# A change to a kernel

A Trainium2 kernel in Tile for eight cores. Each change is traced through the code before it is run; then its result is given, and at the end why.

## The inputs

From the reference program:

~~~python
D_MODEL = 1024
BATCH = 1
SEQ = 512
DEPTH = 2
HEAD_DIM = 64
D_MIX = D_MODEL
DIFF_WIDTH = D_MIX // 2
DIFF_HEADS = DIFF_WIDTH // (2 * HEAD_DIM)
SWA_WIDTH = D_MIX - DIFF_WIDTH
SWA_HEADS = SWA_WIDTH // HEAD_DIM
SWA_KV_HEADS = 2
SWA_GROUP = SWA_HEADS // SWA_KV_HEADS
WINDOW = 128
BLOCK = 128
ROPE_THETA = 10000.0
D_FF = -(-8 * D_MODEL // (3 * 256)) * 256
EPS = 1e-6
NEG = -1e30
DQ_DIFF = DIFF_HEADS * 2 * HEAD_DIM
DK_DIFF = DIFF_HEADS * 2 * HEAD_DIM
DV_DIFF = DIFF_HEADS * 2 * HEAD_DIM
DQ_SWA = SWA_HEADS * HEAD_DIM
DK_SWA = SWA_KV_HEADS * HEAD_DIM
DV_SWA = SWA_KV_HEADS * HEAD_DIM
SPLITS = tuple(np.cumsum([DQ_DIFF, DK_DIFF, DV_DIFF, DQ_SWA, DK_SWA])[:].tolist())
D_IN_PROJ = DQ_DIFF + DK_DIFF + DV_DIFF + DQ_SWA + DK_SWA + DV_SWA
kernel_name = "hymba_diffattn_swa_sink_sandwich_adaln"
_drawn_inputs = setup_float32
def setup_float32(seed: int = 0) -> dict:
    key = jax.random.key(0)
    ks = jax.random.split(key, 20)
    f32 = jnp.float32
    nrm = lambda k, shape, s: jax.random.normal(k, shape, f32) * s
    gain = lambda k, shape: 1.0 + 0.02 * jax.random.normal(k, shape, f32)
    return {
        "x": nrm(ks[0], (BATCH, SEQ, D_MODEL), 1.0),
        "c": nrm(ks[1], (BATCH, D_MODEL), 1.0),
        "ada_w": nrm(ks[2], (DEPTH, D_MODEL, 6 * D_MODEL), 0.5 * D_MODEL ** -0.5),
        "ada_b": nrm(ks[3], (DEPTH, 6 * D_MODEL), 0.02),
        "g_mix_pre": gain(ks[4], (DEPTH, D_MODEL)),
        "g_mix_post": gain(ks[5], (DEPTH, D_MODEL)),
        "g_ffn_pre": gain(ks[6], (DEPTH, D_MODEL)),
        "g_ffn_post": gain(ks[7], (DEPTH, D_MODEL)),
        "w_in": nrm(ks[8], (DEPTH, D_MODEL, D_IN_PROJ), D_MODEL ** -0.5),
        "lambda_q1": nrm(ks[9], (DEPTH, HEAD_DIM), 0.1),
        "lambda_k1": nrm(ks[10], (DEPTH, HEAD_DIM), 0.1),
        "lambda_q2": nrm(ks[11], (DEPTH, HEAD_DIM), 0.1),
        "lambda_k2": nrm(ks[12], (DEPTH, HEAD_DIM), 0.1),
        "subln_g": gain(ks[13], (DEPTH, 2 * HEAD_DIM)),
        "sinks": nrm(ks[14], (DEPTH, SWA_HEADS), 0.5),
        "w_out": nrm(ks[15], (DEPTH, D_MIX, D_MODEL), D_MIX ** -0.5),
        "w_gate": nrm(ks[16], (DEPTH, D_MODEL, D_FF), D_MODEL ** -0.5),
        "w_up": nrm(ks[17], (DEPTH, D_MODEL, D_FF), D_MODEL ** -0.5),
        "w_down": nrm(ks[18], (DEPTH, D_FF, D_MODEL), D_FF ** -0.5),
    }
def setup_float32(seed=0):
    import zlib
    import numpy as np
    out = dict(_drawn_inputs(seed))
    spreads = {}
    factors = {'g_mix_pre': 6.206,
     'g_mix_post': 5.997,
     'g_ffn_pre': 5.162,
     'g_ffn_post': 6.918,
     'lambda_q1': 8.0,
     'lambda_k1': 3.756,
     'lambda_q2': 3.335,
     'lambda_k2': 2.902,
     'subln_g': 6.787,
     'sinks': 8.0}
    for name, (base, spread) in spreads.items():
        noise = np.random.default_rng([zlib.crc32(name.encode()), seed]).standard_normal(out[name].shape)
        drawn = base * np.exp(spread * noise) if base else spread * noise
        out[name] = __import__('jax').numpy.asarray(drawn.astype(out[name].dtype))
    for name, factor in factors.items():
        out[name] = (out[name] * factor).astype(out[name].dtype)
    return out
def setup_inputs():
    return {k: jnp.asarray(v).astype(jnp.bfloat16) for k, v in setup_float32(0).items()}
~~~

## The kernel

This version passes the check below. Parts that the changes do not touch are left out, as marked.

~~~python
import math
import ml_dtypes
import numpy as np
import concourse.bass as bass
import concourse.tile as tile
from concourse import mybir
BF = mybir.dt.bfloat16
F32 = mybir.dt.float32
F16 = mybir.dt.float16
F32R = mybir.dt.float32r
AF = mybir.ActivationFunctionType
ALU = mybir.AluOpType
AX = mybir.AxisListType
ET = mybir.EngineType
ALL = ("core_a", "core_b", "hbm")
GROUPS = [list(range(8))]
L = 2
D = 1024
NEG = 1e30
def input_shard_spec():
    return {
        "c": (None, ALL),
        "ada_w": (None, ALL, None),
        "sinks": (None, ("core_a", "core_b")),
        "w_gate": (None, None, ALL),
        "w_up": (None, None, ALL),
        "w_down": (None, ALL, None),
    }
def _tables():
# ... lines 30 to 54 left out
    p = np.arange(128) % 64
    k = np.arange(128)[None, :]
    for b in range(2):
        q = (32 * (p // 16) + 16 * b + p % 16)[:, None]
        msk[b, :, 0:128] = np.where(k <= q, NEG, 0.0)
        tri = np.where(k > q, NEG, 0.0)
        msk[b, :, 128:256] = tri
        msk[b, :, 640:768] = tri
    return rope.reshape(256, 1536), con.astype(bf), msk.reshape(256, 768).astype(bf)
def weave(main, side, lead=0, m=1, s=1):
    done = object()
    live = [True, True]
    def go(i, g, n):
        for _ in range(n):
            if live[i] and next(g, done) is done:
                live[i] = False
    go(0, main, lead)
    while any(live):
        go(0, main, m)
        go(1, side, s)
def drain(g):
    for _ in g:
        pass
def kernel(tc: tile.TileContext, ins: dict, outs: list) -> None:
    nc = tc.nc
    out = outs[0]
# ... lines 81 to 84 left out
    with (
        tc.sbuf_pool(name="wts", bufs=1) as wp,
        tc.sbuf_pool(name="per", bufs=1) as pp,
        tc.sbuf_pool(name="act", bufs=1) as ap,
        tc.psum_pool(name="ps", bufs=1) as psp,
        tc.manual_schedule(engines={ET.SP}),
    ):
        banks = {"m": 3, "a": 3, "o": 1, "c": 1}
        scratch = {"m": 4, "a": 2, "c": 3, "f": 3}
        def psum(tag, shape=(128, 512), dt=F32):
            return psp.tile(list(shape), dt, name="ps" + tag, tag="ps" + tag, bufs=banks[tag])
        def act(*a, **k):
            return nc.scalar.activation(*a, **k)
        def big(tag, shape, dt=F32):
            return ap.tile(shape, dt, name="big" + tag, tag="big" + tag, bufs=scratch[tag])
        cT = pp.tile([128, 1], BF, name="cT")
        nc.sync.dma_start(out=cT[:], in_=ins["c"][0, :].rearrange("(p o) -> p o", o=1))
        ada = [wp.tile([128, 6144], BF, name=f"ada{l}") for l in range(L)]
        nc.sync.dma_start(out=ada[0][:, 0:2048], in_=ins["ada_w"][0, :, 0:2048])
        con = pp.tile([128, 384], BF, name="con")
        nc.sync.dma_start(out=con[:], in_=con_d[:, :])
        pid_p = nc.gpsimd.partition_id()
        xrow = big("m", [64, 1024], BF)
        for f in range(2):
            nc.gpsimd.dma_start(
                out=xrow[32 * f : 32 * f + 32, :], in_=ins["x"][0, bass.ds(pid_p * 32 + 256 * f, 32), :]
            )
        pid = nc.sync.partition_id()
        rope = [pp.tile([128, 768], F32, name=f"rope{f}") for f in range(2)]
        msk = pp.tile([128, 768], BF, name="msk")
        lamv = pp.tile([128, 4, 2, 64], BF, name="lamv")
        sinkv = pp.tile([128, 2], BF, name="sinkv")
        scr16 = pp.tile([1, 1], F16, name="scr16")
        scr32 = pp.tile([1, 1], F32, name="scr32")
        def gate(src, dt=F16):
            nc.sync.dma_start(out=(scr16 if dt == F16 else scr32)[:], in_=src)
        wk = [wp.tile([128, 8, 256], BF, name=f"wk{l}") for l in range(L)]
        wq = [wp.tile([128, 8, 256], BF, name=f"wq{l}") for l in range(L)]
        wv = [wp.tile([128, 8, 192], BF, name=f"wv{l}") for l in range(L)]
        w_out, wg, wu, wd = [None] * L, [None] * L, [None] * L, [None] * L
        def load_cols(l, dst, c0, n):
            i = pid // 2 if n == 128 else pid // 4
            nc.sync.dma_start(out=dst, in_=ins["w_in"][l, :, bass.ds(i * n + c0, n)].rearrange("(k p) c -> p k c", p=128))
        def load_k(l):
            load_cols(l, wk[l][:, :, 0:128], 512, 128)
            load_cols(l, wk[l][:, :, 128:192], 2048, 64)
        def load_q(l):
            load_cols(l, wq[l][:, :, 0:128], 0, 128)
            load_cols(l, wq[l][:, :, 128:256], 1536, 128)
        def load_v(l):
            load_cols(l, wv[l][:, :, 0:128], 1024, 128)
            load_cols(l, wv[l][:, :, 128:192], 2176, 64)
        def load_rope(f):
            nc.sync.dma_start(out=rope[f][:], in_=rope_d[bass.ds((pid % 2) * 128, 128), 768 * f : 768 * f + 768])
        def load_wout(l):
            t = wp.tile([128, 8, 1024], BF, name=f"wout{l}", tag="wout")
            nc.sync.dma_start(out=t[:], in_=ins["w_out"][l].rearrange("(k p) d -> p k d", p=128))
            w_out[l] = t
        def load_one(l, nm, lst):
            t = wp.tile([128, 8, 352], BF, name=f"{nm}{l}")
            nc.sync.dma_start(out=t[:], in_=ins[nm][l].rearrange("(k p) f -> p k f", p=128))
            lst[l] = t
        def load_wd(l):
            t = wp.tile([128, 3, 1024], BF, name=f"wd{l}")
            nc.sync.dma_start(out=t[:, 0:2, :], in_=ins["w_down"][l, 0:256, :].rearrange("(k p) d -> p k d", p=128))
            nc.sync.dma_start(out=t[0:96, 2, :], in_=ins["w_down"][l, 256:352, :])
            wd[l] = t
        def load_small():
            nc.sync.dma_start(out=msk[:], in_=msk_d[bass.ds((pid % 2) * 128, 128), :])
            for i, nm in enumerate(["lambda_q1", "lambda_k1", "lambda_q2", "lambda_k2"]):
                nc.sync.dma_start(
                    out=lamv[:, i, :, :].rearrange("p l e -> p (l e)"),
                    in_=ins[nm][:, :].rearrange("l e -> (l e)").unsqueeze(0).to_broadcast([128, 128]),
                )
            for i in range(2):
                nc.sync.dma_start(
                    out=sinkv[64 * i : 64 * i + 64, :],
                    in_=ins["sinks"][:, i : i + 1].rearrange("l o -> o l").to_broadcast([64, 2]),
                )
# ... lines 164 to 167 left out
        rowsA = pp.tile([96, 128], BF, name="rowsA")
        nc.sync.dma_start(out=rowsA[:], in_=ins["ada_b"][:, :].rearrange("l (t p) -> (l t) p", p=128))
        rowsB = pp.tile([66, 128], BF, name="rowsB")
# ... lines 171 to 177 left out
        ones_d = pp.tile([128, 128], BF, name="ones_d")
        nc.vector.memset(ones_d[:], 1.0 / 1024)
        ones_e = pp.tile([128, 128], BF, name="ones_e")
        nc.vector.memset(ones_e[:], 1.0 / 128)
        epst = pp.tile([128, 1], F32, name="epst")
        nc.vector.memset(epst[:], 1e-6)
        lv = pp.tile([128, 2], F32, name="lv")
        nc.vector.memset(lv[:], 1.0)
        junk = pp.tile([128, 512], BF, name="junk")
        nc.vector.memset(junk[:], 0.0)
        def warm(n):
            ps = psum("m")
            for _ in range(n):
                nc.tensor.matmul(ps[:], lhsT=ones_d[:], rhs=junk[:], start=True, stop=True, skip_group_check=True)
        warm(7)
        qbs = [[pp.tile([128, 2, 2, 128], dt, name=f"qb{l}_{f}") for f in range(2)] for l, dt in enumerate((F32R, F16))]
        for f in range(2):
            nc.vector.memset(qbs[0][f][:].bitcast(F32), 0.0)
        def sigmoid(dst, src):
            act(dst, src, AF.Exp, scale=-1.0)
            act(dst, dst, AF.Ln, bias=1.0)
            act(dst, dst, AF.Exp, scale=-1.0)
        nc.scalar.preload_act_table_set("natural_log_exp_and_others")
        csig = pp.tile([128, 1], F32, name="csig")
        sigmoid(csig[:], cT[:])
        ca1 = pp.tile([128, 1], F32, name="ca1")
        nc.vector.tensor_tensor(ca1[:], csig[:], cT[:], op=ALU.mult)
        cact = pp.tile([128, 2], BF, name="cact")
        nc.vector.tensor_copy(cact[:, 0:1], ca1[:])
        nc.vector.tensor_tensor(cact[:, 1:2], ca1[:], cact[:, 0:1], op=ALU.subtract)
        class Mods:
            def __init__(self, l, t0, t1):
                self.l, self.t0, self.t1, self.n = l, t0, t1, t1 - t0
            def part(self):
                l, t0, t1, n = self.l, self.t0, self.t1, self.n
                ps = psum("o", (128, n, 2))
                for t in range(t0, t1):
                    nc.tensor.matmul(
                        ps[:, t - t0, :], lhsT=ada[l][:, 128 * t : 128 * t + 128], rhs=cact[:],
                        start=True, stop=True, skip_group_check=True,
                    )
                self.p = pp.tile([128, n], F32, name=f"mpart{l}_{t0}")
                nc.vector.tensor_reduce(self.p[:], ps[:], axis=AX.X, op=ALU.add)
            def alloc(self):
                self.all = pp.tile([128, 8, self.n], F32, name=f"mall{self.l}_{self.t0}")
            def gather(self):
                self.alloc()
                with tc.collective(replica_groups=GROUPS, shared_outs=[self.all[:]], sems=1) as cc:
                    inc = cc.remote_dma_broadcast_einops(
                        self.all[:], self.p[:], remote_sem=cc.sems[0], repeat="R p f -> S p R f"
                    )
                    cc.wait_inc(cc.sems[0], inc, acquire=[self.all[:]])
            def total(self):
                l, t0, t1 = self.l, self.t0, self.t1
                m = pp.tile([128, self.n], F32, name=f"mod{l}_{t0}")
                nc.vector.tensor_reduce(m[:], self.all[:].rearrange("p r n -> p n r"), axis=AX.X, op=ALU.add)
                nc.vector.tensor_tensor(m[:], m[:], bT[:, 48 * l + t0 : 48 * l + t1], op=ALU.add)
                return m
        def stats(sq, ones, n, tag="c"):
            ss = psum(tag, (128, n))
            nchunk = sq.shape[-1] // n
            for k in range(nchunk):
                nc.tensor.matmul(ss[:], lhsT=ones[:], rhs=sq[:, k * n : (k + 1) * n], start=(k == 0), stop=(k == nchunk - 1))
            return ss
        def rsqrt(ss, n):
            ln = ap.tile([128, n], F32, name="ln", tag=f"ln{n}", bufs=3)
            act(ln[:], ss[:], AF.Ln, bias=epst[:])
            rs = ap.tile([128, n], F32, name="rs", tag=f"rs{n}", bufs=3)
            act(rs[:], ln[:], AF.Exp, scale=-0.5)
            return rs
        def bc(t, n=32):
            return t.unsqueeze(2).to_broadcast([128, 8, n])
        def bcr(t, n=32):
            return t[:, None, :].to_broadcast([128, 8, n])
        def scale_vec(name, sc, g, plus1):
            t = pp.tile([128, 8], F32, name=name)
            nc.vector.scalar_tensor_tensor(
                t[:], in0=sc, scalar=(1.0 if plus1 else 0.0), in1=g, op0=ALU.add, op1=ALU.mult
            )
            return t
        def gtile(l, f, hl=0):
            return pp.tile([128, 8, 32, 8], F16, name=f"hq{l}{f}{hl}", tag=f"hq{f}{hl}")
# ... lines 260 to 273 left out
        vT = pp.tile([128, 162], F32, name="vT")
# ... lines 275 to 278 left out
        xT = pp.tile([128, 2, 8, 32], F32, name="xT")
        nc.vector.tensor_copy(xT[:].rearrange("p f k r -> p k f r"), psx[:].rearrange("p k (f r) -> p k f r", f=2))
        rs0 = rsqrt(stats(sq, ones_d, 64), 64)
        rotr = pp.tile([128, 128], F32R, name="rotr")
# ... lines 283 to 289 left out
        for f in range(2):
# ... lines 291 to 293 left out
            hi = ap.tile([128, 32, 8], F16, name="h2", bufs=5)
            kr = lambda t: t[:].rearrange("p r k -> p k r")
            nc.scalar.copy(kr(hi), xa[:])
            lo = ap.tile([128, 32, 8], F16, name="h2", bufs=5)
# ... lines 298 to 300 left out
        hin = [[[gtile(0, f, 0), gtile(0, f, 1)] for f in range(2)], [None, None]]
# ... lines 302 to 318 left out
        id16 = pp.tile([128, 128], BF, name="id16")
        nc.vector.tensor_scalar(id16[:], ident, 16.0, None, op0=ALU.mult)
        gsubs = pp.tile([128, 2], F32, name="gsubs")
        nsink = pp.tile([128, 2], F32, name="nsink")
        def small_vectors():
            lprod = big("m", [128, 2, 2, 64])
            nc.vector.tensor_tensor(lprod[:, 0], lamv[:, 0], lamv[:, 1], op=ALU.mult)
            nc.vector.tensor_tensor(lprod[:, 1], lamv[:, 2], lamv[:, 3], op=ALU.mult)
            lsum = pp.tile([128, 4], F32, name="lsum")
            nc.vector.tensor_reduce(lsum[:], lprod[:].rearrange("p a l e -> p (a l) e"), axis=AX.X, op=ALU.add)
            lexp = pp.tile([128, 4], F32, name="lexp")
            act(lexp[:], lsum[:], AF.Exp)
            nc.vector.tensor_tensor(lv[64:128, :], lexp[64:128, 2:4], lexp[64:128, 0:2], op=ALU.subtract)
            nc.vector.tensor_scalar(nsink[:], sinkv[:], -1.0, None, op0=ALU.mult)
            for l in range(L):
                li = 0.8 - 0.6 * math.exp(-0.3 * l)
                nc.vector.tensor_scalar(lv[64:128, l : l + 1], lv[64:128, l : l + 1], -li, None, op0=ALU.add)
                nc.vector.tensor_scalar(gsubs[:, l : l + 1], gsub[l], 1.0 - li, None, op0=ALU.mult)
        m0r, m1 = Mods(0, 16, 48), Mods(1, 0, 48)
        fw = [128, 128, 96]
        kT = [pp.tile([128, 2, 512], dt, name=f"kT{l}") for l, dt in enumerate((F32R, F16))]
        va = [pp.tile([128, 4, 256], F16, name=f"va{l}") for l in range(L)]
        def qkv(l, f):
            hs = hin[l][f]
            RT, MT = (F32R, F32) if l == 0 else (F16, F16)
            rotm = rotr[:] if l == 0 else rot
            rb = lambda a, n: rope[f][:, None, a : a + n].to_broadcast([128, 2, n])
            Kp = psum("m", (128, 2, 256))
            for i, hx in enumerate(hs):
                for u in range(2):
                    for k in range(8):
                        nc.tensor.matmul(
                            Kp[:, u], lhsT=wk[l][:, k, 128 * u : 128 * u + 128],
                            rhs=hx[:].rearrange("p r t k -> p (r t) k")[:, :, k],
                            start=(i == 0 and u == 0 and k == 0), stop=(i == len(hs) - 1 and k == 7), skip_group_check=True)
                    yield
            rk = big("m", [128, 2, 256], RT)
            nc.scalar.copy(rk[:], Kp[:])
            ak = big("m", [128, 2, 256], MT)
            nc.vector.tensor_tensor(ak[:], Kp[:], rb(0, 256), op=ALU.mult)
            Qp = psum("m", (128, 2, 128))
            Rk = None
            for i, hx in enumerate(hs):
                for u in range(2):
                    for k in range(8):
                        nc.tensor.matmul(
                            Qp[:, u].rearrange("p (r t) -> p r t", r=8), lhsT=wq[l][:, k, 128 * u : 128 * u + 128],
                            rhs=hx[:].rearrange("p r (b t) k -> p r b t k", b=2)[:, :, bass.ds(bq_t, 1), :, k],
                            start=(i == 0 and u == 0 and k == 0), stop=(i == len(hs) - 1 and k == 7), skip_group_check=True)
                    if Rk is None:
                        Rk = psum("m", (128, 2, 256))
                        nc.tensor.matmul(Rk[:], lhsT=rotm, rhs=rk[:], start=True, stop=True)
                        bk = big("m", [128, 2, 256], MT)
                        nc.vector.tensor_tensor(bk[:], Rk[:], rb(256, 256), op=ALU.mult)
                        nc.vector.tensor_tensor(kT[l][:, :, 256 * f : 256 * f + 256], ak[:], bk[:], op=ALU.add)
                    yield
            rq = big("m", [128, 2, 128], RT)
            nc.scalar.copy(rq[:], Qp[:])
            aq = big("m", [128, 2, 128], MT)
            nc.vector.tensor_tensor(aq[:], Qp[:], rb(512, 128), op=ALU.mult)
            Vp = psum("m", (128, 2, 192))
            for j in range(2):
                for k in range(8):
                    nc.tensor.matmul(Vp[:, j], lhsT=hs[0][:].rearrange("p r t k -> p (r t) k")[:, 128 * j : 128 * j + 128, k], rhs=wv[l][:, k, :],
                                     start=(j == 0 and k == 0), stop=(k == 7), skip_group_check=True)
                if j == 0:
                    Rq = psum("m", (128, 2, 128))
                    nc.tensor.matmul(Rq[:], lhsT=rotm, rhs=rq[:], start=True, stop=True)
                    bq = big("m", [128, 2, 128], MT)
                    nc.vector.tensor_tensor(bq[:], Rq[:], rb(640, 128), op=ALU.mult)
                    for i in range(2):
                        v = lambda t: t[64 * i : 64 * i + 64].rearrange("p u (j r) -> p u j r", j=2)
                        nc.vector.tensor_tensor(qbs[l][f][64 * i : 64 * i + 64, :, :, 64 * i : 64 * i + 64], v(aq), v(bq), op=ALU.add)
                    yield
            nc.scalar.copy(va[l][:, 2 * f : 2 * f + 2, 0:192], Vp[:])
            nc.scalar.copy(va[l][:, 2 * f : 2 * f + 2, 192:256], Vp[:, :, 128:192])
            yield
        m_swa = msk[:, 0:256]
        m_dif = msk[:, 256:768]
        tsw = {}
        class Unit:
            def __init__(self, l, unit, j, Od, Os):
                self.l, self.unit, self.j = l, unit, j
                self.i0 = 0 if unit == 0 else max(0, j - 1)
                self.nb = j + 1 - self.i0
                self.nk = 128 * self.nb
                self.o = (Od, Os)[unit][:, j % 2, :]
            def scores(self):
                l, u, j = self.l, self.unit, self.j
                self.S = psum("a", (128, self.nk))
                nc.tensor.matmul(self.S[:], lhsT=qbs[l][j // 2][:, u, j % 2, :],
                                 rhs=kT[l][:, u, 128 * self.i0 : 128 * j + 128], start=True, stop=True)
            def maxes(self):
                nk, l = self.nk, self.l
                self.nm = ap.tile([128, 1], F32, name="nm", bufs=8)
                if self.unit == 0:
                    t = big("a", [128, 512])
                    nc.vector.tensor_tensor_reduce(t[:, 0:nk], self.S[:], m_dif[:, 512 - nk : 512], 1.0, 3e38, ALU.add, ALU.min, accum_out=self.nm[:])
                    self.tin, self.ne = t[:, 0:nk], nk
                else:
                    t = tsw[l, self.j]
                    nc.vector.tensor_tensor_reduce(t[:, 256 - nk : 256], self.S[:], m_swa[:, 256 - nk : 256], 1.0, nsink[:, l : l + 1], ALU.add, ALU.min, accum_out=self.nm[:])
                    self.tin, self.ne = t[:, 256 - nk : 257], nk + 1
            def expo(self):
                self.P = ap.tile([128, 513], F16, name="P", bufs=3)
                self.sm = ap.tile([128, 1], F32, name="sm", bufs=8)
                act(self.P[:, 0 : self.ne], self.tin, AF.Exp, bias=self.nm[:], scale=-1.0, accum_out=self.sm[:])
            def recip(self):
                l = self.l
                rc = ap.tile([128, 1], F32, name="rc", bufs=8)
                nc.vector.reciprocal(rc[:], self.sm[:])
                self.dg = ap.tile([128, 128], F16, name="dg", bufs=3)
                if self.unit == 0:
                    nc.vector.tensor_scalar(self.dg[:, 0:64], sel64, rc[:], lv[:, l : l + 1], op0=ALU.mult, op1=ALU.mult)
                else:
                    nc.vector.tensor_scalar(self.dg[:], ident, rc[:], None, op0=ALU.mult)
            def transp(self):
                self.nq = nq = 64 if self.unit == 0 else 128
                self.PT = psum("a", (128, self.nb, nq))
                for b in range(self.nb):
                    nc.tensor.matmul(self.PT[:, b, :], lhsT=self.P[:, 128 * b : 128 * b + 128], rhs=self.dg[:, 0:nq], start=True, stop=True, skip_group_check=True)
            def evac(self):
                pt = ap.tile([128, 256], F16, name="pt", bufs=3)
                self.pt = pt[:, 0 : self.nb * self.nq].rearrange("p (b q) -> p b q", b=self.nb)
                nc.scalar.copy(self.pt, self.PT[:])
            def av(self):
                u = self.unit
                for b in range(self.nb):
                    nc.tensor.matmul(self.o, lhsT=va[self.l][:, self.i0 + b, 128 * u : 128 * u + 128], rhs=self.pt[:, b, :],
                                     start=(b == 0), stop=(b == self.nb - 1), skip_group_check=True)
        oas = {}
        rows = lambda t: t.rearrange("p j (s t) -> p (j s) t", t=16)
        rows4 = lambda t: t.rearrange("p j (s t) -> p j s t", t=16)
        def attn(l, f):
            O = psum("o", (128, 384))
            Od = O[:, 0:128].rearrange("p (j q) -> p j q", j=2)
            Os = O[:, 128:384].rearrange("p (j q) -> p j q", j=2)
            units = [Unit(l, u, 2 * f + j, Od, Os) for u in range(2) for j in range(2)]
            for j in range(2):
                t = pp.tile([128, 257], F32, name=f"tsw{2 * f + j}", tag=f"tsw{2 * f + j}")
                nc.vector.tensor_copy(t[:, 256:257], nsink[:, l : l + 1])
                tsw[l, 2 * f + j] = t
            n = 4
            for i in range(2):
                units[i].scores()
            units[0].maxes()
            units[0].expo()
            yield
            for i in range(n + 1):
                if i + 1 < n:
                    units[i + 1].maxes()
                    units[i + 1].expo()
                if i + 2 < n:
                    units[i + 2].scores()
                if i < n:
                    units[i].recip()
                    units[i].transp()
                    units[i].evac()
                yield
                if i >= 1:
                    units[i - 1].av()
                if i == 2:
                    sqc = ap.tile([128, 128], BF, name="sqc", bufs=2)
                    act(sqc[:], Od.rearrange("p j r -> p (j r)"), AF.Square)
                    tmp = ap.tile([128, 2, 64], F32, name="odg", bufs=2)
                    nc.vector.tensor_scalar(tmp[:], Od, gsubs[:, l : l + 1], None, op0=ALU.mult)
                if i == 3:
                    ss = stats(sqc, ones_e, 128, "a")
                    rs = rsqrt(ss, 128)
                    ost = ap.tile([128, 8, 2, 16], F16, name="ost", bufs=2)
                    nc.vector.tensor_tensor(ost[:, :, 0], rows(tmp[:]), rs[:].rearrange("p (r t) -> p r t", t=16), op=ALU.mult)
            for i in range(2):
                (nc.vector.tensor_copy, nc.scalar.copy)[i](
                    ost[64 * i : 64 * i + 64, :, 1].rearrange("p (j s) t -> p j s t", j=2), rows4(Os[64 * i : 64 * i + 64, :, 64 * i : 64 * i + 64]))
            oa = pp.tile([128, 8, 2, 16], F16, name=f"oa{f}", tag=f"oa{f}")
            with tc.collective(replica_groups=GROUPS, shared_outs=[oa[:]], sems=1) as cc:
                inc = cc.remote_dma_broadcast_einops(
                    oa[:].rearrange("p r u t -> p r (u t)"), ost[:].rearrange("p r u t -> p r (u t)"),
                    remote_sem=cc.sems[0], rearrange="R p S f -> S p R f")
                cc.wait_inc(cc.sems[0], inc, acquire=[oa[:]])
            oas[l, f] = oa
            yield
        def norm_add(x, y, gg, dst=None):
            w = y.shape[-1]
            sq = ap.tile([128, 8 * w], BF, name="sqh", tag=f"sqh{w}", bufs=3)
            act(sq[:], y[:].rearrange("p k r -> p (k r)"), AF.Square)
            t = big("c", [128, 8, w])
            nc.vector.tensor_tensor(t[:], y[:], bc(gg, w), op=ALU.mult)
            yield
            rs = rsqrt(stats(sq, ones_d, w), w)
            nc.vector.tensor_tensor(t[:], t[:], bcr(rs, w), op=ALU.mult)
            if dst is None:
                nc.vector.tensor_tensor(x, x, t[:], op=ALU.add)
            else:
                pairs = lambda a: a.rearrange("p k (q j) -> p k q j", j=2)
                nc.vector.tensor_tensor(dst.rearrange("p k (j q) -> p k q j", j=2), pairs(x), pairs(t[:]), op=ALU.add)
        def norm_mod(x, A, B, dst):
            sq = ap.tile([128, 256], BF, name="sqh", tag="sqh32", bufs=3)
            act(sq[:], x.rearrange("p k r -> p (k r)"), AF.Square)
            t = big("c", [128, 8, 32])
            nc.vector.tensor_tensor(t[:], x, bc(A), op=ALU.mult)
            yield
            rs = rsqrt(stats(sq, ones_d, 32), 32)
            nc.vector.tensor_tensor(t[:], t[:], bcr(rs), op=ALU.mult)
            nc.vector.tensor_tensor(dst, t[:], bc(B), op=ALU.add)
        def gather_h(dst, h2):
            with tc.collective(replica_groups=GROUPS, shared_outs=[dst[:]], sems=1) as cc:
                inc = cc.remote_dma_broadcast_einops(dst[:], h2[:], remote_sem=cc.sems[0], repeat="R p c f -> S p R c f")
                cc.wait_inc(cc.sems[0], inc, acquire=[dst[:]])
        mvec = {}
        has = {}
        def mixer_out(l, f):
            y = psum("c", (128, 8, 32))
            for dt in range(8):
                for kc in range(8):
                    u, t = kc // 4, kc % 4
                    nc.tensor.matmul(y[:, dt, :], lhsT=w_out[l][:, kc, 128 * dt : 128 * dt + 128],
                                     rhs=oas[l, f][:, 2 * t : 2 * t + 2, u],
                                     start=(kc == 0 and dt == 0), stop=(kc == 7), skip_group_check=True)
                if dt == 3:
                    yield
            v = mvec[l]
            yield from norm_add(xT[:, f], y, v["G1"])
            h2 = ap.tile([128, 8, 32], F16, name="h2", bufs=5)
            yield from norm_mod(xT[:, f], v["A2"], v["sh2"], h2[:])
            ha = pp.tile([128, 8, 8, 32], F16, name=f"ha{f}", tag=f"hq{f}0")
            gather_h(ha, h2)
            has[l, f] = ha
            yield
        yas = {}
        pieces = {(0, 0): [(0, 32)], (0, 1): [(0, 32)], (1, 0): [(0, 32)], (1, 1): [(0, 32)]}
        def ffn(l, f, mid=None):
            acts = [None] * 3
            for ft in (2, 0, 1):
                n = fw[ft]
                ps = psum("m", (128, 2, 256))
                for k in range(8):
                    for i, w in enumerate((wg[l], wu[l])):
                        nc.tensor.matmul(ps[0:n, i, :].rearrange("p (r t) -> p r t", r=8), lhsT=w[:, k, 128 * ft : 128 * ft + n],
                                         rhs=has[l, f][:, :, k, :], start=(k == 0 and i == 0), stop=(k == 7), skip_group_check=True)
                    if k == 3:
                        yield
                th = big("f", [128, 256])
                sigmoid(th[0:n], ps[0:n, 0, :])
                a1 = big("f", [128, 256])
                nc.vector.tensor_tensor(a1[0:n], th[0:n], ps[0:n, 0, :], op=ALU.mult)
                a2 = ap.tile([128, 256], F16, name="a2", bufs=6)
                nc.vector.scalar_tensor_tensor(a2[0:n], in0=a1[0:n], scalar=1.0 / 16, in1=ps[0:n, 1, :], op0=ALU.mult, op1=ALU.mult)
                acts[ft] = a2
                yield
            if mid is not None:
                mid()
            yst = ap.tile([128, 8, 8, 32], F16, name=f"yst{f}", tag=f"yst{f}")
            for d in range(4):
                yp = psum("m", (128, 2, 256))
                for ft in (2, 0, 1):
                    for i2 in range(2):
                        dt = 2 * d + i2
                        nc.tensor.matmul(yp[:, i2, :], lhsT=wd[l][0 : fw[ft], ft, 128 * dt : 128 * dt + 128],
                                         rhs=acts[ft][0 : fw[ft], :], start=(ft == 2 and i2 == 0), stop=(ft == 1), skip_group_check=True)
                eng = nc.vector.tensor_copy if d % 2 == 0 else nc.scalar.copy
                eng(yst[:, :, 2 * d : 2 * d + 2, :].rearrange("p s c r -> p c s r"), yp[:].rearrange("p c (s r) -> p c s r", s=8))
                if d < 3:
                    yield
            ya = pp.tile([128, 8, 8, 32], F16, name=f"ya{f}", tag=f"hq{f}1")
            with tc.collective(replica_groups=GROUPS, shared_outs=[ya[:]], sems=1) as cc:
                inc = cc.remote_dma_broadcast_einops(ya[:], yst[:], remote_sem=cc.sems[0], rearrange="R p S c f -> S p R c f")
                cc.wait_inc(cc.sems[0], inc, acquire=[ya[:]])
            yas[l, f] = ya
            yield
        def reduce_y(l, f):
            y = psum("c", (128, 8, 32))
            for r in range(8):
                nc.tensor.matmul(y[:], lhsT=id16[:], rhs=yas[l, f][:, r], start=(r == 0), stop=(r == 7))
            return y
        def ffn_out_a(f):
            y = reduce_y(0, f)
            yield from norm_add(xT[:, f], y, mvec[0]["G2"])
        def ffn_out_b(f):
            h2 = ap.tile([128, 32, 8], F16, name="h2", bufs=5)
            yield from norm_mod(xT[:, f], mvec[1]["A1"], mvec[1]["sh1"], h2[:].rearrange("p r k -> p k r"))
            t = gtile(1, f)
            gather_h(t, h2)
            hin[1][f] = [t]
            yield
        def last(f):
            y = reduce_y(1, f)
            xo = ap.tile([128, 8, 32], BF, name="xo", bufs=2)
            yield from norm_add(xT[:, f], y, mvec[1]["G2"], dst=xo[:])
            yield
            pso = psum("c", (32, 1024), BF)
            for k in range(8):
                nc.tensor.transpose(pso[:, 128 * k : 128 * k + 128], xo[:, k, :], ident)
            orow = big("c", [32, 1024], BF)
            nc.vector.tensor_copy(orow[:, 0:640], pso[:, 0:640])
            nc.scalar.copy(orow[:, 640:1024], pso[:, 640:1024])
            fin = pp.tile([128, 2, 1024], BF, name=f"fin{f}", tag=f"hq{f}1")
            with tc.collective(replica_groups=GROUPS, shared_outs=[fin[:]], sems=1) as cc:
                inc = cc.remote_dma_broadcast_einops(fin[:], orow[:], remote_sem=cc.sems[0], repeat="R (j p) f -> S (R p) j f", sizes=dict(p=16, S=8))
                cc.wait_inc(cc.sems[0], inc, acquire=[fin[:]])
            nc.sync.dma_start(out=out[0, 256 * f : 256 * f + 256, :].rearrange("(q j) d -> q j d", j=2), in_=fin[:])
            yield
        def vectors(l):
            if l == 0:
                t, o = m0r.total(), 0
                mvec[0] = {}
            else:
                t, o = m1.total(), 16
                mvec[1] = dict(sh1=t[:, 0:8], A1=scale_vec("A1_1", t[:, 8:16], gT[0][1], True))
            gt1, sh2, sc2, gt2 = (t[:, o + 8 * i : o + 8 * i + 8] for i in range(4))
            mvec[l].update(
                G1=scale_vec(f"G1_{l}", gt1, gT[1][l], False), A2=scale_vec(f"A2_{l}", sc2, gT[2][l], True),
                sh2=sh2, G2=scale_vec(f"G2_{l}", gt2, gT[3][l], False))
        def chain(*gs):
            for g in gs:
                yield from g
        drain(qkv(0, 0))
        small_vectors()
        drain(attn(0, 0))
        m0r.part()
        m0r.gather()
        vectors(0)
        gate(oas[0, 0][0:1, 0, 0, 0:1])
        load_one(0, "w_gate", wg)
        load_one(0, "w_up", wu)
        load_wd(0)
        drain(mixer_out(0, 0))
        drain(qkv(0, 1))
        drain(attn(0, 1))
        drain(mixer_out(0, 1))
        gate(has[0, 0][0:1, 0, 0, 0:1])
        nc.sync.dma_start(out=ada[1][:], in_=ins["ada_w"][1])
        drain(ffn(0, 0))
        drain(ffn_out_a(0))
        gate(yas[0, 0][0:1, 0, 0, 0:1])
        load_k(1)
        load_q(1)
        load_v(1)
        nc.gpsimd.tensor_copy(wk[1][:, :, 192:256], wk[1][:, :, 128:192])
        m1.part()
        m1.gather()
        vectors(1)
        drain(ffn_out_b(0))
        drain(ffn(0, 1))
        drain(ffn_out_a(1))
        drain(ffn_out_b(1))
        gate(yas[0, 1][0:1, 0, 0, 0:1])
        load_wout(1)
        drain(qkv(1, 0))
        drain(attn(1, 0))
        gate(hin[1][1][0][0:1, 0, 0, 0:1])
        load_one(1, "w_gate", wg)
        load_one(1, "w_up", wu)
        load_wd(1)
        drain(mixer_out(1, 0))
        drain(qkv(1, 1))
        drain(attn(1, 1))
        drain(mixer_out(1, 1))
        drain(ffn(1, 0))
        drain(last(0))
        drain(ffn(1, 1))
        drain(last(1))
~~~

## The check

Each version is built for the chip and then run in the instruction-level simulator with its race detector on. The run must end, and the outputs must be finite and agree with the reference within bounds. A version can fail by a data race, a semaphore race, a deadlock, NaN or inf, wrong values, a read of memory that it has not written, or a refusal by the build. The simulator fills memory that was never written with NaN and refuses most reads of bytes that still belong to an earlier tile. Tile gives a tile its slot at its first write; tiles of one tag take their slots in the order in which the code first writes them, while other ready work may be reordered; a deadlock over slots is found when the kernel is built.

## Change 1, to the kernel above

~~~diff
--- before.py
+++ after.py
@@ -61,20 +61,32 @@
         msk[b, :, 128:256] = tri
         msk[b, :, 640:768] = tri
     return rope.reshape(256, 1536), con.astype(bf), msk.reshape(256, 768).astype(bf)
-def weave(main, side, lead=0, m=1, s=1):
-    done = object()
-    live = [True, True]
-    def go(i, g, n):
-        for _ in range(n):
-            if live[i] and next(g, done) is done:
-                live[i] = False
-    go(0, main, lead)
-    while any(live):
-        go(0, main, m)
-        go(1, side, s)
-def drain(g):
-    for _ in g:
-        pass
+def emit(stages):
+    t, done, gens, ready = 0.0, {}, {}, {}
+    todo = list(stages)
+    while todo:
+        best = None
+        for st in todo:
+            name, fn, needs = st
+            if name not in ready:
+                if not all(n in done for n in needs):
+                    continue
+                ready[name] = max([done[n] for n in needs], default=0.0)
+                gens[name] = fn()
+            if ready[name] <= t:
+                best = st
+                break
+        if best is None:
+            t = min(ready[st[0]] for st in todo if st[0] in ready)
+            continue
+        name = best[0]
+        try:
+            pe, lat = next(gens[name])
+            t += pe
+            ready[name] = t + lat
+        except StopIteration:
+            done[name] = ready[name]
+            todo.remove(best)
 def kernel(tc: tile.TileContext, ins: dict, outs: list) -> None:
     nc = tc.nc
     out = outs[0]
@@ -87,7 +99,7 @@
         tc.sbuf_pool(name="per", bufs=1) as pp,
         tc.sbuf_pool(name="act", bufs=1) as ap,
         tc.psum_pool(name="ps", bufs=1) as psp,
-        tc.manual_schedule(engines={ET.SP}),
+        tc.manual_schedule(engines={ET.SP, ET.Activation, ET.PE, ET.DVE, ET.Pool}),
     ):
         banks = {"m": 3, "a": 3, "o": 1, "c": 1}
         scratch = {"m": 4, "a": 2, "c": 3, "f": 3}
@@ -351,13 +363,15 @@
                             Kp[:, u], lhsT=wk[l][:, k, 128 * u : 128 * u + 128],
                             rhs=hx[:].rearrange("p r t k -> p (r t) k")[:, :, k],
                             start=(i == 0 and u == 0 and k == 0), stop=(i == len(hs) - 1 and k == 7), skip_group_check=True)
-                    yield
+                    if (i, u) != (len(hs) - 1, 1):
+                        yield 1.0, 0
             rk = big("m", [128, 2, 256], RT)
             nc.scalar.copy(rk[:], Kp[:])
             ak = big("m", [128, 2, 256], MT)
             nc.vector.tensor_tensor(ak[:], Kp[:], rb(0, 256), op=ALU.mult)
+            yield 1.0, 0
             Qp = psum("m", (128, 2, 128))
-            Rk = None
+            n = 0
             for i, hx in enumerate(hs):
                 for u in range(2):
                     for k in range(8):
@@ -365,17 +379,20 @@
                             Qp[:, u].rearrange("p (r t) -> p r t", r=8), lhsT=wq[l][:, k, 128 * u : 128 * u + 128],
                             rhs=hx[:].rearrange("p r (b t) k -> p r b t k", b=2)[:, :, bass.ds(bq_t, 1), :, k],
                             start=(i == 0 and u == 0 and k == 0), stop=(i == len(hs) - 1 and k == 7), skip_group_check=True)
-                    if Rk is None:
+                    n += 1
+                    if n == 2:
                         Rk = psum("m", (128, 2, 256))
                         nc.tensor.matmul(Rk[:], lhsT=rotm, rhs=rk[:], start=True, stop=True)
                         bk = big("m", [128, 2, 256], MT)
                         nc.vector.tensor_tensor(bk[:], Rk[:], rb(256, 256), op=ALU.mult)
                         nc.vector.tensor_tensor(kT[l][:, :, 256 * f : 256 * f + 256], ak[:], bk[:], op=ALU.add)
-                    yield
+                    if n < 2 * len(hs):
+                        yield 0.6, 0
             rq = big("m", [128, 2, 128], RT)
             nc.scalar.copy(rq[:], Qp[:])
             aq = big("m", [128, 2, 128], MT)
             nc.vector.tensor_tensor(aq[:], Qp[:], rb(512, 128), op=ALU.mult)
+            yield 0.6, 0
             Vp = psum("m", (128, 2, 192))
             for j in range(2):
                 for k in range(8):
@@ -389,10 +406,10 @@
                     for i in range(2):
                         v = lambda t: t[64 * i : 64 * i + 64].rearrange("p u (j r) -> p u j r", j=2)
                         nc.vector.tensor_tensor(qbs[l][f][64 * i : 64 * i + 64, :, :, 64 * i : 64 * i + 64], v(aq), v(bq), op=ALU.add)
-                    yield
+                    yield 0.9, 0
             nc.scalar.copy(va[l][:, 2 * f : 2 * f + 2, 0:192], Vp[:])
             nc.scalar.copy(va[l][:, 2 * f : 2 * f + 2, 192:256], Vp[:, :, 128:192])
-            yield
+            yield 0.8, 0.8
         m_swa = msk[:, 0:256]
         m_dif = msk[:, 256:768]
         tsw = {}
@@ -463,7 +480,7 @@
                 units[i].scores()
             units[0].maxes()
             units[0].expo()
-            yield
+            yield 0.3, 0.9
             for i in range(n + 1):
                 if i + 1 < n:
                     units[i + 1].maxes()
@@ -474,7 +491,8 @@
                     units[i].recip()
                     units[i].transp()
                     units[i].evac()
-                yield
+                if i < n:
+                    yield 0.3, 0.4
                 if i >= 1:
                     units[i - 1].av()
                 if i == 2:
@@ -487,6 +505,8 @@
                     rs = rsqrt(ss, 128)
                     ost = ap.tile([128, 8, 2, 16], F16, name="ost", bufs=2)
                     nc.vector.tensor_tensor(ost[:, :, 0], rows(tmp[:]), rs[:].rearrange("p (r t) -> p r t", t=16), op=ALU.mult)
+                if 1 <= i < n:
+                    yield 0.2, 0.3
             for i in range(2):
                 (nc.vector.tensor_copy, nc.scalar.copy)[i](
                     ost[64 * i : 64 * i + 64, :, 1].rearrange("p (j s) t -> p j s t", j=2), rows4(Os[64 * i : 64 * i + 64, :, 64 * i : 64 * i + 64]))
@@ -497,14 +517,14 @@
                     remote_sem=cc.sems[0], rearrange="R p S f -> S p R f")
                 cc.wait_inc(cc.sems[0], inc, acquire=[oa[:]])
             oas[l, f] = oa
-            yield
+            yield 0.2, 2.2
         def norm_add(x, y, gg, dst=None):
             w = y.shape[-1]
             sq = ap.tile([128, 8 * w], BF, name="sqh", tag=f"sqh{w}", bufs=3)
             act(sq[:], y[:].rearrange("p k r -> p (k r)"), AF.Square)
             t = big("c", [128, 8, w])
             nc.vector.tensor_tensor(t[:], y[:], bc(gg, w), op=ALU.mult)
-            yield
+            yield 1.0, 0.6
             rs = rsqrt(stats(sq, ones_d, w), w)
             nc.vector.tensor_tensor(t[:], t[:], bcr(rs, w), op=ALU.mult)
             if dst is None:
@@ -517,7 +537,7 @@
             act(sq[:], x.rearrange("p k r -> p (k r)"), AF.Square)
             t = big("c", [128, 8, 32])
             nc.vector.tensor_tensor(t[:], x, bc(A), op=ALU.mult)
-            yield
+            yield 0.25, 2.0
             rs = rsqrt(stats(sq, ones_d, 32), 32)
             nc.vector.tensor_tensor(t[:], t[:], bcr(rs), op=ALU.mult)
             nc.vector.tensor_tensor(dst, t[:], bc(B), op=ALU.add)
@@ -536,7 +556,7 @@
                                      rhs=oas[l, f][:, 2 * t : 2 * t + 2, u],
                                      start=(kc == 0 and dt == 0), stop=(kc == 7), skip_group_check=True)
                 if dt == 3:
-                    yield
+                    yield 1.0, 0
             v = mvec[l]
             yield from norm_add(xT[:, f], y, v["G1"])
             h2 = ap.tile([128, 8, 32], F16, name="h2", bufs=5)
@@ -544,10 +564,10 @@
             ha = pp.tile([128, 8, 8, 32], F16, name=f"ha{f}", tag=f"hq{f}0")
             gather_h(ha, h2)
             has[l, f] = ha
-            yield
+            yield 0.25, 4.2
         yas = {}
         pieces = {(0, 0): [(0, 32)], (0, 1): [(0, 32)], (1, 0): [(0, 32)], (1, 1): [(0, 32)]}
-        def ffn(l, f, mid=None):
+        def ffn(l, f):
             acts = [None] * 3
             for ft in (2, 0, 1):
                 n = fw[ft]
@@ -557,7 +577,7 @@
                         nc.tensor.matmul(ps[0:n, i, :].rearrange("p (r t) -> p r t", r=8), lhsT=w[:, k, 128 * ft : 128 * ft + n],
                                          rhs=has[l, f][:, :, k, :], start=(k == 0 and i == 0), stop=(k == 7), skip_group_check=True)
                     if k == 3:
-                        yield
+                        yield 1.0, 0
                 th = big("f", [128, 256])
                 sigmoid(th[0:n], ps[0:n, 0, :])
                 a1 = big("f", [128, 256])
@@ -565,47 +585,57 @@
                 a2 = ap.tile([128, 256], F16, name="a2", bufs=6)
                 nc.vector.scalar_tensor_tensor(a2[0:n], in0=a1[0:n], scalar=1.0 / 16, in1=ps[0:n, 1, :], op0=ALU.mult, op1=ALU.mult)
                 acts[ft] = a2
-                yield
-            if mid is not None:
-                mid()
+                yield 1.0, 0
             yst = ap.tile([128, 8, 8, 32], F16, name=f"yst{f}", tag=f"yst{f}")
-            for d in range(4):
-                yp = psum("m", (128, 2, 256))
-                for ft in (2, 0, 1):
+            def part(d, yp, fts):
+                for ft in fts:
                     for i2 in range(2):
                         dt = 2 * d + i2
                         nc.tensor.matmul(yp[:, i2, :], lhsT=wd[l][0 : fw[ft], ft, 128 * dt : 128 * dt + 128],
                                          rhs=acts[ft][0 : fw[ft], :], start=(ft == 2 and i2 == 0), stop=(ft == 1), skip_group_check=True)
+            def evac(d, yp):
                 eng = nc.vector.tensor_copy if d % 2 == 0 else nc.scalar.copy
                 eng(yst[:, :, 2 * d : 2 * d + 2, :].rearrange("p s c r -> p c s r"), yp[:].rearrange("p c (s r) -> p c s r", s=8))
-                if d < 3:
-                    yield
+            yps = []
+            for d in range(2):
+                yps.append(psum("m", (128, 2, 256)))
+                part(d, yps[d], (2, 0))
+            yield 1.0, 1.2
+            for d in range(2):
+                part(d, yps[d], (1,))
+                evac(d, yps[d])
+            yield 0.5, 0
+            for d in range(2, 4):
+                yp = psum("m", (128, 2, 256))
+                part(d, yp, (2, 0, 1))
+                evac(d, yp)
+                if d == 2:
+                    yield 0.75, 0
             ya = pp.tile([128, 8, 8, 32], F16, name=f"ya{f}", tag=f"hq{f}1")
             with tc.collective(replica_groups=GROUPS, shared_outs=[ya[:]], sems=1) as cc:
                 inc = cc.remote_dma_broadcast_einops(ya[:], yst[:], remote_sem=cc.sems[0], rearrange="R p S c f -> S p R c f")
                 cc.wait_inc(cc.sems[0], inc, acquire=[ya[:]])
             yas[l, f] = ya
-            yield
+            yield 0.75, 3.2
         def reduce_y(l, f):
             y = psum("c", (128, 8, 32))
             for r in range(8):
                 nc.tensor.matmul(y[:], lhsT=id16[:], rhs=yas[l, f][:, r], start=(r == 0), stop=(r == 7))
             return y
-        def ffn_out_a(f):
+        def ffn_out(f):
             y = reduce_y(0, f)
             yield from norm_add(xT[:, f], y, mvec[0]["G2"])
-        def ffn_out_b(f):
             h2 = ap.tile([128, 32, 8], F16, name="h2", bufs=5)
             yield from norm_mod(xT[:, f], mvec[1]["A1"], mvec[1]["sh1"], h2[:].rearrange("p r k -> p k r"))
             t = gtile(1, f)
             gather_h(t, h2)
             hin[1][f] = [t]
-            yield
+            yield 0.25, 4.2
         def last(f):
             y = reduce_y(1, f)
             xo = ap.tile([128, 8, 32], BF, name="xo", bufs=2)
             yield from norm_add(xT[:, f], y, mvec[1]["G2"], dst=xo[:])
-            yield
+            yield 0.25, 1.8
             pso = psum("c", (32, 1024), BF)
             for k in range(8):
                 nc.tensor.transpose(pso[:, 128 * k : 128 * k + 128], xo[:, k, :], ident)
@@ -617,7 +647,7 @@
                 inc = cc.remote_dma_broadcast_einops(fin[:], orow[:], remote_sem=cc.sems[0], repeat="R (j p) f -> S (R p) j f", sizes=dict(p=16, S=8))
                 cc.wait_inc(cc.sems[0], inc, acquire=[fin[:]])
             nc.sync.dma_start(out=out[0, 256 * f : 256 * f + 256, :].rearrange("(q j) d -> q j d", j=2), in_=fin[:])
-            yield
+            yield 0.5, 0
         def vectors(l):
             if l == 0:
                 t, o = m0r.total(), 0
@@ -629,52 +659,78 @@
             mvec[l].update(
                 G1=scale_vec(f"G1_{l}", gt1, gT[1][l], False), A2=scale_vec(f"A2_{l}", sc2, gT[2][l], True),
                 sh2=sh2, G2=scale_vec(f"G2_{l}", gt2, gT[3][l], False))
-        def chain(*gs):
-            for g in gs:
-                yield from g
-        drain(qkv(0, 0))
-        small_vectors()
-        drain(attn(0, 0))
-        m0r.part()
-        m0r.gather()
-        vectors(0)
-        gate(oas[0, 0][0:1, 0, 0, 0:1])
-        load_one(0, "w_gate", wg)
-        load_one(0, "w_up", wu)
-        load_wd(0)
-        drain(mixer_out(0, 0))
-        drain(qkv(0, 1))
-        drain(attn(0, 1))
-        drain(mixer_out(0, 1))
-        gate(has[0, 0][0:1, 0, 0, 0:1])
-        nc.sync.dma_start(out=ada[1][:], in_=ins["ada_w"][1])
-        drain(ffn(0, 0))
-        drain(ffn_out_a(0))
-        gate(yas[0, 0][0:1, 0, 0, 0:1])
-        load_k(1)
-        load_q(1)
-        load_v(1)
-        nc.gpsimd.tensor_copy(wk[1][:, :, 192:256], wk[1][:, :, 128:192])
-        m1.part()
-        m1.gather()
-        vectors(1)
-        drain(ffn_out_b(0))
-        drain(ffn(0, 1))
-        drain(ffn_out_a(1))
-        drain(ffn_out_b(1))
-        gate(yas[0, 1][0:1, 0, 0, 0:1])
-        load_wout(1)
-        drain(qkv(1, 0))
-        drain(attn(1, 0))
-        gate(hin[1][1][0][0:1, 0, 0, 0:1])
-        load_one(1, "w_gate", wg)
-        load_one(1, "w_up", wu)
-        load_wd(1)
-        drain(mixer_out(1, 0))
-        drain(qkv(1, 1))
-        drain(attn(1, 1))
-        drain(mixer_out(1, 1))
-        drain(ffn(1, 0))
-        drain(last(0))
-        drain(ffn(1, 1))
-        drain(last(1))
+        def mods(l):
+            m = (m0r, m1)[l]
+            m.part()
+            m.gather()
+            yield 1.5, 2.5
+            vectors(l)
+            yield 0, 0.5
+        def loads(*fns):
+            def go():
+                for fn in fns:
+                    fn()
+                yield 0, 0
+            return go
+        def wait(us):
+            def go():
+                yield 0, us
+            return go
+        def load_ffn0():
+            gate(oas[0, 0][0:1, 0, 0, 0:1])
+            load_one(0, "w_gate", wg)
+            load_one(0, "w_up", wu)
+            load_wd(0)
+        def load_ada1():
+            gate(has[0, 0][0:1, 0, 0, 0:1])
+            nc.sync.dma_start(out=ada[1][:], in_=ins["ada_w"][1])
+        def load_in1():
+            gate(yas[0, 0][0:1, 0, 0, 0:1])
+            load_k(1)
+            load_q(1)
+            load_v(1)
+            nc.gpsimd.tensor_copy(wk[1][:, :, 192:256], wk[1][:, :, 128:192])
+        def load_out1():
+            gate(yas[0, 1][0:1, 0, 0, 0:1])
+            load_wout(1)
+        def load_ffn1():
+            gate(hin[1][1][0][0:1, 0, 0, 0:1])
+            load_one(1, "w_gate", wg)
+            load_one(1, "w_up", wu)
+            load_wd(1)
+        def small():
+            small_vectors()
+            yield 0, 0
+        S = lambda fn, *a: lambda: fn(*a)
+        emit([
+            ("ldffn0", loads(load_ffn0), ["attn00"]),
+            ("ldada1", loads(load_ada1), ["mix00"]),
+            ("ldin1", loads(load_in1), ["ffn00"]),
+            ("ldout1", loads(load_out1), ["ffn01"]),
+            ("ldffn1", loads(load_ffn1), ["out1"]),
+            ("w0", wait(12.0), []),
+            ("w1", wait(6.0), ["ldada1"]),
+            ("qkv00", S(qkv, 0, 0), []),
+            ("small", small, ["qkv00"]),
+            ("attn00", S(attn, 0, 0), ["small"]),
+            ("mods0", S(mods, 0), ["w0"]),
+            ("mix00", S(mixer_out, 0, 0), ["attn00", "mods0"]),
+            ("attn01", S(attn, 0, 1), ["qkv01", "attn00"]),
+            ("mix01", S(mixer_out, 0, 1), ["attn01", "mix00"]),
+            ("qkv01", S(qkv, 0, 1), ["qkv00"]),
+            ("ffn00", S(ffn, 0, 0), ["mix00", "qkv01"]),
+            ("mods1", S(mods, 1), ["w1"]),
+            ("out0", S(ffn_out, 0), ["ffn00", "mods1"]),
+            ("ffn01", S(ffn, 0, 1), ["mix01", "ffn00"]),
+            ("out1", S(ffn_out, 1), ["ffn01"]),
+            ("attn10", S(attn, 1, 0), ["qkv10", "attn01"]),
+            ("qkv10", S(qkv, 1, 0), ["out0", "ldin1", "ffn01"]),
+            ("mix10", S(mixer_out, 1, 0), ["attn10"]),
+            ("attn11", S(attn, 1, 1), ["qkv11", "attn10"]),
+            ("mix11", S(mixer_out, 1, 1), ["attn11", "mix10"]),
+            ("qkv11", S(qkv, 1, 1), ["out1", "qkv10"]),
+            ("ffn10", S(ffn, 1, 0), ["mix10", "qkv11"]),
+            ("last0", S(last, 0), ["ffn10"]),
+            ("ffn11", S(ffn, 1, 1), ["mix11", "ffn10"]),
+            ("last1", S(last, 1), ["ffn11"]),
+        ])
~~~

### Trace

**Step 1. The diff, hunk by hunk.**
- `weave` and `drain` give way to `emit`, a build-time clock that picks the first listed stage whose `ready` is at most `t`.
- `tc.manual_schedule` grows from SP to SP, Activation, PE, DVE and Pool.
- `qkv`: yields become `(pe, lat)` pairs; the Rk rotation moves from the first to the second Q group (`n == 2`). Tags psm, bigm.
- `attn`: priced yields, plus a second yield per trip for `1 <= i < n`. Tags psa, pso, P, dg, pt, among others.
- `norm_add`, `norm_mod`, `mixer_out`, `last`: priced yields. Tags psc, bigc, sqh, among others.
- `ffn`: `mid` goes; the down projection for d = 0, 1 is split into `(2, 0)` then `(1,)`, holding two psm banks.
- `ffn_out_a` and `ffn_out_b` merge into `ffn_out`.
- The straight list of `drain` calls becomes 30 named stages with needs; `mods(l)` does `part`, `gather`, then `vectors`.

**Step 2. Who writes `mvec`, `w_out`, `wg`, `ada[1]` before use?**
`mix00` needs `mods0`, so `mvec[0]` exists. `ldffn0` becomes ready at `done["attn00"]`, is listed first, and precedes `mix00`, hence `ffn00`. `ldout1` is ready at `done["ffn01"]`, and `qkv10` is ready no earlier and listed later, so `w_out[1]` is set before `mix10`. `ldffn1` is ready at `done["out1"]`, ahead of `qkv11` and so of `ffn10`. `ada[1]` is loaded in `ldada1`, and `mods1` needs `w1`, which needs `ldada1`. `out1` does not name `mods1`, although it reads `mvec[1]["A1"]`. On the clock, `mods1` is ready 6.0 after `ldada1`, while `out1` lies behind two `ffn` stages of 9.0 PE units each, and `mods1` is listed before `ffn01`. The order holds.

**Step 3. The `hq` slots.**
`ha` takes `hq{f}0` after the readers of `hin[0][f]`: `qkv00` precedes `mix00`, and `attn01` needs `qkv01` before `mix01`. `gtile(1, f)` follows `ffn(0, f)` by the needs of `out0` and `out1`. The gates that read `has[0, 0]`, `yas[0, 0]`, `yas[0, 1]` and `hin[1][1]` are emitted before the next tile of their tag, because load stages stand first in the list. No cycle arises there.

**Step 4. The moved Rk and the split `ffn`.**
With two entries in `hs`, n runs 1 to 4 and Rk is issued at n = 2; with one entry n runs 1, 2, so Rk still exists. kT is written before the stage ends. In `ffn`, `yps[0]` and `yps[1]` hold two of three psm banks over the 1.2 latency. Each bank's first matmul has `ft == 2 and i2 == 0`, and the second column half finds its bits clear; the Trainium skill's PSUM page describes this as one `first_mm` per bank with disjoint columns. Accumulation is intact. If `qkv` or another `ffn` runs in that gap, it can find only one free psm bank; that question stands until the order of emission is known.

**Step 5. What does PSUM tag `pso` hold, with `banks["o"] = 1`?**
Two printed users share it: `O = psum("o", (128, 384))` in `attn`, and `ps = psum("o", (128, n, 2))` in `Mods.part`. O gets its slot at its first write, `units[0].av()`, in trip i = 1 after the first yield. It stays in use through the `av` calls of trips 2, 3 and 4 and the copies from Os after the loop. Before, `m0r.part()` ran after `drain(attn(0, 0))`. Now `mods0` needs only `["w0"]`. Can it be emitted between the first and last `av` of `attn00`?

**Step 6. The clock by hand.**
- t = 0: `w0` yields `(0, 12.0)`, so its ready is 12.0.
- `qkv00`: 4 × 1.0 for K, 4 × 0.6 for Q, 0.9, then 0.8 with latency 0.8. t = 8.1, ready 8.9. No other stage is ready, so t jumps to 8.9 and `qkv00` is done.
- `small` costs 0 and is done at 8.9.
- `attn00` first step, `0.3, 0.9`: t = 9.2, ready 10.1.
- `qkv01`, 1.0: t = 10.2.
- `attn00`, trip 0, `0.3, 0.4`: t = 10.5, ready 10.9.
- `qkv01`, 1.0: t = 11.5.
- `attn00`, trip 1 first half, `0.3, 0.4`: t = 11.8, ready 12.2.
- `w0` is not ready at 11.8; `qkv01`, 1.0: t = 12.8.
- `w0` ends, `done["w0"]` = 12.0.
- Both `attn00` (12.2) and `mods0` (12.0) qualify; `attn00` is listed first. It emits `units[0].av()`, the first write of O, and yields `0.2, 0.3`: t = 13.0, ready 13.3.
- At 13.0 `attn00` is not ready. `mods0` is, and it stands before `qkv01` in the list. It runs `m.part()` and `m.gather()` in one step.

No comparison is within rounding distance apart from exact ones, such as the jump to 8.9, which use the stored value itself.

**Step 7. What the machine gets.**
PE order is now: `av` of unit 0 into O, then the 32 matmuls of `m0r.part` into a second `pso` tile, then the `av` of units 1, 2 and 3. The `pso` tag has one slot. The first matmul of `m0r.part` must wait until O is released, which requires every accessor of O, `units[1].av()` to `units[3].av()` and the Os copies included. Those matmuls stand behind it on PE.

Could PE pass it? `ET.PE` is now in `manual_schedule`, so the code order is kept. The Trainium skill's TensorE page says that matmuls start and complete in program order and only weight loads are pulled ahead. The cycle closes: the `part` matmul waits for O, and O waits for matmuls behind the `part` matmul. Would a different slot order break it? O's first write is already emitted, so O holds the slot.

**Step 8. Remaining places.**
The later `mods1` on `pso` and the psm question of step 4 come after this point and cannot be met first. The left-out lines, among them the earlier `Mods(0, 0, ...)` use, run before `emit` and cannot release O. Operand legality in the diff is unchanged: the Pool copy is SBUF to SBUF, and the matmul shapes are the old ones.

**Step 9. Weighing.**
The `pso` cycle follows from fixed numbers and does not depend on run timing, so it should be met on every build. Slots are resolved when the kernel is built, so a deadlock report there is the forecast, ahead of any value or race question.

Verdict before the run: it deadlocks (chance of passing: 4 in 100).

### Result

The version deadlocked.

~~~text
concourse.bass_interp.DeadlockException: Deadlock detected!
Tile pso_493 (needed by I-494, InstMatmult from kernel.py::227) is waiting for a slot of tag 'pso' (without tag= or offset=, a tile's tag is its name) of pool 'ps' (bufs=1); all of that tag's slots are held by pso_420.
If the tiles on a line above must be live at the same time, raise bufs= for their tag or give some of them another tag.
Core 0, ins I-495, InstMatmult from kernel.py::227 deadlocked waiting for instruction I-494, InstMatmult from kernel.py::227 to start in instruction I-495
Core 0, ins I-496, InstMatmult from kernel.py::227 deadlocked waiting for instruction I-495, InstMatmult from kernel.py::227 to start in instruction I-496
Core 0, ins I-498, InstMatmult from kernel.py::227 deadlocked waiting for instruction I-496, InstMatmult from kernels/tile_own_3
~~~

## Trying a fix

Steps 5 to 7 found this fault: pso_493 is the tile of `Mods.part`, its first matmul I-494 waits for the one slot, and pso_420 is O of `attn`; I-495 and later only queue behind it. The message is cut. `mods1` can meet O likewise, so both late calls need another tag.

~~~diff
--- before.py
+++ after.py
@@ -221,7 +221,7 @@
             def __init__(self, l, t0, t1):
                 self.l, self.t0, self.t1, self.n = l, t0, t1, t1 - t0
-            def part(self):
+            def part(self, tag="o"):
                 l, t0, t1, n = self.l, self.t0, self.t1, self.n
-                ps = psum("o", (128, n, 2))
+                ps = psum(tag, (128, n, 2))
                 for t in range(t0, t1):
                     nc.tensor.matmul(
@@ -662,5 +662,5 @@
         def mods(l):
             m = (m0r, m1)[l]
-            m.part()
+            m.part("a")
             m.gather()
             yield 1.5, 2.5
~~~

At every yield of `attn` at most one S tile is still open on psa, which has three slots, and `part` frees its tile in the same step, so neither `mods` stage can wait on later code. The bank total stays 8. The needs keep `ffn` and `qkv` apart, which also settles psm. What remains is a hidden fault in the new order of collectives or of slots. Chance of passing: 87 in 100.

The patched version passed the check.

The run confirms that moving both late `part` calls off `pso` ends the deadlock; the patched version was not run on a chip. It does not test `mods1` apart from `mods0`, since one line serves both. The try was wrong that `mods1` can meet O likewise. With the printed numbers, `attn01` emits its last accesses to O at t = 28.3. `mix00` is done at 30.1, and `w1` holds `mods1` until at least 36.1. The next O is that of `attn10`, which needs `mods1` through `qkv10` and `out0`. Only the call in `mods0` needed another tag; moving the one in `mods1` guards against other prices in `emit`. The patch cures the fault for the check and keeps the overlap; it gives up a `psa` bank while `part` runs. `out1` still reads `mvec[1]` without naming `mods1` among its needs, so only the clock guards that read.

## Why change 1 failed

A tile holds its slot from its first write to its last accessor, by the tool's release rule. When all slots of a tag are held, the first write of a further tile must not stand, on an engine kept in code order, ahead of the instructions that would free one of them. Here the tag has one slot. The single slot comes from `banks`, the order from `emit`.

Before the change, `drain(attn(0, 0))` ended before `m0r.part()`, and no other stage was emitted inside an `attn`.

On a chip. The build stops while the instructions are being ordered, so no program exists and nothing reaches a chip.

The trace in hindsight. The forecast was right, by the cause that the message names. Steps 5 to 7 decided it and hold: the single `pso` slot, the clock to t = 13.0, and the PE order.

Step 4 left open whether the two banks held in `ffn` could starve `psm`. The needs answer it: `ffn00` waits for `qkv01`, `qkv10` for `ffn01`, `ffn10` for `qkv11`, and each `ffn` for the one before, so no `qkv` or other `ffn` runs in that gap. The patched version keeps the split and passed. Step 8 rested on left-out lines for the earlier `Mods(0, 0, ...)` use; the message does not involve them, and the patched version leaves that call on its old tag.

To carry over. When a fixed order of calls becomes a computed interleaving and an engine is scheduled manually, list each tag, in PSUM or SBUF, of which a stage holds slots across a yield. Then use the needs and the clock to see whether another stage can first write that tag in between while all its slots are held. One-slot tags come first.
